# A change to a kernel

A Trainium2 kernel in raw Bass. Each change is traced through the code before it is run; then its result is given, and at the end why.

## The inputs

From the reference program:

~~~python
D_MODEL = 1024
BATCH = 1
SEQ = 256
DEPTH = 4
DEC_BATCH = 8
DEC_SEQ = 8
PAST_LEN = 2048
PAGE_SIZE = 128
N_MIXERS = 4
EPS = 1e-6
CHUNK = 128
D_A = D_MODEL
A_GROUPS = 8
A_GDIM = D_A // A_GROUPS
POOL_WINDOWS = (2, 4, 8, 16)
POOL_GROUPS = len(POOL_WINDOWS)
POOL_GDIM = D_MODEL // POOL_GROUPS
POOL_BUF = max(POOL_WINDOWS) - 1
D_C = D_MODEL
CONV_WIDTH = 31
CONV_BUF = CONV_WIDTH - 1
GDN_HEADS = 8
GDN_DK = 128
GDN_DV = 128
GDN_CONV = 4
GDN_BUF = GDN_CONV - 1
GDN_QKV = GDN_HEADS * (2 * GDN_DK + GDN_DV)
GDN_CHUNK = 64
D_FF = 2816
FFN_CONV = 3
FFN_BUF = FFN_CONV - 1
N_A = (DEPTH + 3) // 4
N_B = (DEPTH + 2) // 4
N_C = (DEPTH + 1) // 4
N_D = DEPTH // 4
kernel_name = 'hybrid_chunkmlp_pool_conformer_gdn_step'
F32 = jnp.float32
~~~

The reference program's inputs, by name, type and shape:

~~~text
x_prompt: float32 [1, 256, 1024]
x_sample: float32 [8, 8, 1024]
state_pool: float32 [1, 8, 15, 1024]
state_conv: float32 [1, 8, 30, 1024]
state_gdn_conv: float32 [1, 8, 3, 3072]
state_gdn_S: float32 [1, 8, 8, 128, 128]
state_ffn_conv: float32 [4, 8, 2, 2816]
norm_mix_g: float32 [4, 1024]
norm_ffn_g: float32 [4, 1024]
norm_final_g: float32 [1024]
a_w_in: float32 [1, 1024, 2048]
a_b_in: float32 [1, 2048]
a_ln_g: float32 [1, 1024]
a_ln_b: float32 [1, 1024]
a_w_s: float32 [1, 8, 128, 128]
a_b_s: float32 [1, 8, 128]
a_w_out: float32 [1, 1024, 1024]
b_w_grp: float32 [1, 4, 256, 256]
b_scale: float32 [1, 1024]
c_w_pw1: float32 [1, 1024, 2048]
c_b_pw1: float32 [1, 2048]
c_w_dw: float32 [1, 31, 1024]
c_b_dw: float32 [1, 1024]
c_ln_g: float32 [1, 1024]
c_ln_b: float32 [1, 1024]
c_w_pw2: float32 [1, 1024, 1024]
c_b_pw2: float32 [1, 1024]
d_w_qkv: float32 [1, 1024, 3072]
d_w_conv: float32 [1, 4, 3072]
d_w_ab: float32 [1, 1024, 16]
d_dt_bias: float32 [1, 8]
d_a_log: float32 [1, 8]
d_w_g: float32 [1, 1024, 1024]
d_o_norm_g: float32 [1, 128]
d_w_out: float32 [1, 1024, 1024]
f_w_up: float32 [4, 1024, 5632]
f_w_dw: float32 [4, 3, 2816]
f_b_dw: float32 [4, 2816]
f_w_down: float32 [4, 2816, 1024]
~~~

## The kernel

This version passes the check below. Parts that the changes do not touch are left out, as marked.

~~~python
from contextlib import ExitStack
import concourse.bass as bass
from concourse import mybir
F32 = mybir.dt.float32
F32R = mybir.dt.float32r
ACT = mybir.ActivationFunctionType
ALU = mybir.AluOpType
P = 128
D = 1024
KT = D // P
SEQ, NB, DEC = 256, 8, 8
NT = SEQ + NB * DEC
DEPTH = 4
DFF = 2816
FT = DFF // P
# ... lines 16 to 18 left out
ARENA = 10984
CONVW = 31
PETAPS = 14
POOLW = (2, 4, 8, 16)
CHUNK = 64
CHUNKS = SEQ // CHUNK
TW = 3 * P
# ... lines 26 to 29 left out
FW, PW, CW, QW = padded(2), padded(15), padded(30), padded(3)
def _columns():
    at, out = 0, {}
# ... lines 33 to 38 left out
COL, NCOL = _columns()
# ... lines 40 to 47 left out
START, _u = {}, 0
for _n, _l, _c, _w in PHASES:
    START[_n, _l] = _u
    _u += _c
UNITS = _u
def cols_of(u):
    for n, l, c, w in PHASES:
        if START[n, l] <= u < START[n, l] + c:
            return w or down_cols(u - START[n, l])
    return 0
# ... lines 58 to 63 stand in the diff
    return h + SEQ
class Steps:
    def __init__(self, eng, sem):
        self.eng, self.sem, self.n, self.off = eng, sem, 0, 0
    def mark(self, ins):
        ins.then_inc(self.sem, 1)
        self.n += 1
    def wait(self, but=0):
        self.eng.wait_ge(self.sem, self.off + (self.n - but))
    def enter(self, b, first, per):
        self.at, self.per = self.n, per
        self.off = b * per
        self.n -= first * per
    def leave(self, first, count):
        self.n += first * self.per
        assert self.n - self.at == self.per, (self.n - self.at, self.per)
        self.n += (count - 1) * self.per
        self.off = 0
def trunk_kernel(nc, t, out, layers=DEPTH):
    ctx = ExitStack()
    with ctx:
        def sb(name, shape, dt=F32):
            return ctx.enter_context(nc.sbuf_tensor(name, shape, dt))
        def sem(name):
            return ctx.enter_context(nc.semaphore(name))
        bank = [ctx.enter_context(nc.psum_tensor(f"bank{i}", [P, 512], F32)) for i in range(8)]
        acc = bank[:4]
        stat = bank[4]
        mixb = bank[5:8]
        raw = [sb(f"raw{i}", [P, UNIT]) for i in range(SLOTS)]
        whi = [sb(f"whi{i}", [P, UNIT], F32R) for i in range(SLOTS)]
# ... lines 95 to 100 stand in the diff
        Hh_spare = nc.alloc_sbuf_tensor_at("Hh_spare", [P, spare], F32, offset=nc.sbuf_base - 4 * spare)
        Hl = sb("Hl", [P, FT * NT], F32R)
        Hl_spare = nc.alloc_sbuf_tensor_at("Hl_spare", [P, spare], F32, offset=nc.sbuf_base - 4 * spare)
        par = sb("par", [P, NCOL])
        R = sb("R", [P, NT])
        sd = sb("sd", [P, NT])
        ssq = sb("ssq", [P, NT])
        sq = [sb(f"sq{i}", [P, TW]) for i in range(2)]
        hbuf = [sb(f"hbuf{i}", [P, NT]) for i in range(2)]
        tmp = [sb(f"tmp{i}", [P, NT]) for i in range(2)]
        tmb = [sb(f"tmb{i}", [P, NT]) for i in range(2)]
# ... lines 112 to 116 left out
        ones = sb("ones", [P, P])
        ident = sb("ident", [P, P])
        eps = sb("eps", [P, 1])
        M = sb("M", [P, ARENA])
        raw_full = [sem(f"raw_full{i}") for i in range(SLOTS)]
        hi_ready, lo_ready, unit_done = sem("hi_ready"), sem("lo_ready"), sem("unit_done")
        half_ready = sem("half_ready")
        evac = sem("psum_evacuated")
        g_hi, g_ready = sem("g_hi"), sem("g_ready")
        sq_ready, ssq_ready = sem("sq_ready"), sem("ssq_ready")
        stat_done, std_ready = sem("stat_done"), sem("std_ready")
        h_mid, h_hi, h_ready = sem("h_mid"), sem("h_hi"), sem("h_ready")
# ... lines 129 to 131 left out
        consts = sem("consts")
        dve_steps = sem("dve_steps")
        ln_sum, ln_stat, ln_std = sem("ln_sum"), sem("ln_stat"), sem("ln_std")
        gelu_done = sem("gelu_done")
        v_ready, vT_done, vtok_ready, mixed = sem("v_ready"), sem("vT_done"), sem("vtok_ready"), sem("mixed")
# ... lines 137 to 142 stand in the diff
        conv_taps, tanh_ready, silu_ready = sem("conv_taps"), sem("tanh_ready"), sem("silu_ready")
        l2sq_ready, l2sums = sem("l2sq_ready"), sem("l2sums")
        qk_ready, qk_hist, qk_tail = sem("qk_ready"), sem("qk_history"), sem("qk_tail")
# ... lines 146 to 156 left out
        y_ready, y_stored, fout, stored = sem("y_ready"), sem("y_stored"), sem("fout"), sem("stored")
        def col(name, i=0):
            at = COL[name] + i if isinstance(i, int) else i + COL[name]
            return par[:, at:at + 1] if isinstance(at, int) else par[:, bass.ds(at, 1)]
        def tile_of(buf, m, width=NT):
            return buf[:, m * width:(m + 1) * width] if isinstance(m, int) else buf[:, bass.ds(m * width, width)]
        def prompt(ap):
            return ap[:, 0:SEQ]
        def sample(ap, b=NB):
            return ap[:, SEQ:NT].rearrange("p (b t) -> p b t", b=b)
        def in_pad(ap, h, first, n):
            at = padded_at(h)
            return ap[:, at:at + NB * (h + DEC)].rearrange("p (b t) -> p b t", b=NB)[:, :, first:first + n]
        def tails(ap, h):
            return ap[:, SEQ - DEC:SEQ - DEC + (NB + 1) * (h + DEC)].rearrange("p (b t) -> p b t", b=NB + 1)[:, :, DEC:DEC + h]
        V3, U3 = M[:, 0:KT * NT], M[:, KT * NT:2 * KT * NT]
        at = 2 * KT * NT
        wsT = M[:, at:at + 1024]
# ... lines 175 to 184 stand in the diff
        diag = [M[:, 7296 + i * PETAPS * P:7296 + (i + 1) * PETAPS * P] for i in range(2)]
        room = [[M, 0, ARENA], [Hh_spare, 0, spare], [Hl_spare, 0, spare]]
# ... lines 187 to 205 left out
        VN = two(CHUNKS * P)
# ... lines 207 to 218 left out
        ftq = [stat[:, 0:QW], mixb[1][:, 0:QW]]
# ... lines 220 to 222 left out
        zeroed = [a[:, NT:TW] for a in (kh + vf)] + VN + VNs + [G1, RW, sq[0][:, NT:TW], sq[1][:, NT:TW]] \
            + [f[:, 0:3] for f in fpad]
# ... lines 225 to 231 stand in the diff
            return ap.rearrange("p (n t) -> p n t", n=3)
        def bcast(ap, n, w):
            return ap.rearrange("p (n t) -> p n t", n=1).to_broadcast([P, n, w])
        def sampled(ap, n=DEC):
            return ap.rearrange("p (b t) -> p b t", b=NB)
# ... lines 237 to 240 left out
        NORMS = 2 * layers
# ... lines 242 to 244 left out
        def _(sp):
            sp.dma_start(par[:, :], t["par"]).then_inc(par_in, 16)
            sp.dma_start(X[:, :], t["x"]).then_inc(x_in, 16)
# ... lines 248 to 302 left out
            for name, l, n, w in phases:
# ... lines 304 to 340 left out
                if name == "f_up" and l == 2:
# ... lines 342 to 345 left out
                    for m in range(KT):
                        z = tile_of(zpad, m, CW)
                        sp.dma_start(out["conv_p"][m], z[:, SEQ:SEQ + 30]).then_inc(stored, 16)
                        sp.dma_start(out["conv_s"][m], in_pad(z, 30, DEC, 30)).then_inc(stored, 16)
# ... lines 350 to 355 left out
                if name == "f_up":
                    if l == 0:
                        sp.wait_ge(unit_done, START["f_up", 0] + 1)
                        sp.dma_start(out["chunk_v"], V3.rearrange("p (m t) -> p m t", t=NT)[:, :, 128:NT])\
                            .then_inc(stored, 16)
                        if layers > 1:
# ... lines 362 to 368 stand in the diff
                            for m in range(KT):
                                sp.dma_start(in_pad(tile_of(zpad, m, CW), 30, 0, 30), t["c_st"][m])\
                                    .then_inc(conv_in, 16)
                if name == "f_down":
                    sp.wait_ge(tail_ready, (l + 1) * FT)
                    sp.dma_start(out["ffn"][l], fnew[:, 0:FT * 18]).then_inc(fout, 16)
            for m in range(KT):
                sp.wait_ge(y_ready, m + 1)
                sp.dma_start(out["y"][:, m * NT:(m + 1) * NT], tile_of(X, m)).then_inc(y_stored, 16)
            sp.wait_ge(y_stored, 16 * KT)
            sp.wait_ge(fout, 16 * layers)
            sp.wait_ge(stored, 16 * (1, 2, 18, GDN_STORED)[layers - 1])
        @block.gpsimd
        def _(pool):
            pool.memset(ones[:, :], 1.0).then_inc(consts, 1)
            pool.memset(eps[:, :], EPS).then_inc(consts, 1)
            pool.memset(ident[:, :], 0.0).then_inc(consts, 1)
            pool.wait_ge(consts, 3)
            pool.affine_select(out=ident[:, :], in_=ident[:, :], compare_op=ALU.not_equal, fill=1.0,
                               base=0, pattern=[[-1, P]], channel_multiplier=1).then_inc(consts, 1)
            for i in range(2):
                pool.memset(fpad[i][:, :], 0.0).then_inc(consts, 1)
            def split_lo(u, k, w):
                pool.wait_ge(hi_ready, u + 1)
                if not isinstance(u, int) or u >= SLOTS:
                    pool.wait_ge(unit_done, u - (SLOTS - 1))
                half = w // P // 2 * P
                pool.tensor_tensor(wlo[k][:, 0:half], raw[k][:, 0:half], whi[k][:, 0:half].bitcast(F32),
                                   ALU.subtract).then_inc(half_ready, 1)
                pool.tensor_tensor(wlo[k][:, half:w], raw[k][:, half:w], whi[k][:, half:w].bitcast(F32),
                                   ALU.subtract).then_inc(lo_ready, 1)
# ... lines 400 to 411 left out
            def gdn_pair(b):
# ... lines 413 to 427 left out
                for x in range(2):
                    h = b * 2 + x
                    pool.wait_ge(sv_done, h + 1)
                    last = sampled(eg[x][:, SEQ:NT])[:, :, DEC - 1:DEC].to_broadcast([P, NB, P])
                    pool.tensor_tensor(sampled(SS[x]), sampled(SS[x]), last, ALU.mult).then_inc(sdec_ready, 1)
                for x in range(2):
                    h = b * 2 + x
                    pool.wait_ge(vns_ready, h + 1)
# ... lines 436 to 441 stand in the diff
                    for k in range(4):
                        split_lo(k, k, w)
                    first = 1
                    pool.wait_ge(mix_in, 48)
                    for ap, width in ((wsT, 128), (wbd, 64)):
                        v = ap.rearrange("p (g i) -> p g i", i=width)
                        pool.affine_select(out=v, in_=v, compare_op=ALU.is_ge, fill=0.0, base=0,
                                           pattern=[[0, KT], [1, width]], channel_multiplier=-1)\
                            .then_inc(consts, 1)
                if name == "d_out":
                    first = 1
                if name == "d_vg":
# ... lines 454 to 458 left out
                    continue
                if name == "c_pw1":
                    pool.wait_ge(par_in, 16)
                    conv_body(0)
# ... lines 463 to 468 stand in the diff
                if name == "d_ab":
                    pool.wait_ge(stored, 16 * 18)
# ... lines 471 to 482 stand in the diff
            def unit(u, k, hh, hl, dst, tiles, start=True, stop=True, ready=None):
                pe.wait_ge(hi_ready, u + 1)
                pe.wait_ge(half_ready, u + 1)
                for n, kt in enumerate(tiles):
                    if n == len(tiles) // 2:
                        pe.wait_ge(lo_ready, u + 1)
                    if ready:
                        pe.wait_ge(ready[0], ready[1] + kt + 1)
                    h, lo = tile_of(hh, kt), tile_of(hl, kt)
                    wh, wl = whi[k][:, n * P:(n + 1) * P], wlo[k][:, n * P:(n + 1) * P]
                    nc.tensor.matmul(dst, wh, h, start=start and n == 0, stop=False)
                    nc.tensor.matmul(dst, wh, lo, start=False, stop=False)
                    ins = nc.tensor.matmul(dst, wl, h, start=False, stop=stop and n == len(tiles) - 1)
                ins.then_inc(unit_done, 1)
            def in_unit(u, k, ready=None):
                if not isinstance(u, int) or u > 2:
                    pe.wait_ge(evac, u - 2)
                unit(u, k, Gh, Gl, acc[k][:, 0:NT], range(KT), ready=ready)
            def norm_stat(e):
                pe.wait_ge(ssq_ready, KT * (e + 1))
                if e == 0:
                    pe.wait_ge(consts, 1)
                nc.tensor.matmul(stat[:, 0:NT], ones[:, :], ssq[:, :], start=True, stop=True).then_inc(stat_done, 1)
            def ln_stat_sum(n):
                pe.wait_ge(ln_sum, n)
# ... lines 508 to 514 stand in the diff
            def more_bodies(name, l, first, end):
                u0 = START[name, l]
                with pe.Fori(first, end) as b:
                    for k in range(4):
                        in_unit(b * 4 + (u0 + k), k)
            def out_phase(name, l, tiles_of):
                u0, h0 = START[name, l], htile(l, False)
                for m in range(KT):
                    pe.wait_ge(evac, u0 + m - 2)
                    unit(u0 + m, m % 4, Hh, Hl, acc[m % 4][:, 0:NT], tiles_of(m), ready=(h_ready, h0))
            def down_phase(l):
                u0, h0 = START["f_down", l], htile(l, True)
                def out_tile(u, i, free, ready=None):
                    pe.wait_ge(evac, free)
                    for q, (a, z) in enumerate(PARTS):
# ... lines 530 to 539 stand in the diff
                down_phase(l)
            first_body("a_in", 0, 0)
            for k in range(4):
                in_unit(4 + k, k)
            in_unit(8, 0)
            in_unit(9, 1)
# ... lines 546 to 551 left out
            pe.wait_ge(consts, 8)
            def v_transposes(g):
# ... lines 554 to 556 left out
                v, dst = tile_of(V3, g), mixb[g % 2]
                nc.tensor.transpose(dst[:, 0:128], v[:, 0:128], ident[:, :])
                nc.tensor.transpose(dst[:, 128:256], v[:, 128:256], ident[:, :])
                nc.tensor.transpose(dst[0:64, 256:384], v[:, 256:320], ident[:, :]).then_inc(vT_done, 1)
            def position_mix(g):
# ... lines 562 to 564 left out
                vt, w, dst = vtok[g % 2], wsT[:, g * 128:(g + 1) * 128], mixb[2]
# ... lines 566 to 571 left out
                if g + 1 < KT:
                    v_transposes(g + 1)
                position_mix(g)
# ... lines 575 to 582 stand in the diff
                def conv_taps_of(m, i):
                    pe.wait_ge(z_ready, m + 1)
                    pe.wait_ge(diag_ready, m + 1)
                    if not isinstance(m, int) or m >= 2:
                        pe.wait_ge(conv_read, m - 1)
                    z, at = tile_of(zpad, m, CW), padded_at(30)
                    zs = z[:, at:at + NB * 38].rearrange("p (b t) -> p b t", b=NB)
                    for part in range(2):
                        for n in range(PETAPS):
                            k = DVETAPS + n
                            src = zs[:, :, k:k + DEC] if part else z[:, k:k + SEQ]
                            dst = sample(mixb[i]) if part else prompt(mixb[i])
# ... lines 595 to 601 stand in the diff
                in_unit(u0 + 3, 3)
                conv_taps_of(0, 0)
                with pe.Fori(1, 4) as b:
# ... lines 605 to 611 left out
                out_phase("c_pw2", 2, lambda m: range(KT))
                ffn(2)
            if layers > 3:
# ... lines 615 to 621 stand in the diff
                    pe.wait_ge(l2sq_ready, n + 1)
                    for c in range(3):
                        at = n + 16 * c
                        dst = mixb[0][:, at:at + 1] if isinstance(at, int) else mixb[0][:, bass.ds(at, 1)]
                        ins = nc.tensor.matmul(dst, sq[i][:, c * P:(c + 1) * P], ones[:, 0:1], start=True, stop=True)
                    ins.then_inc(l2sums, 1)
                def turn(dst, src, n=3, w=P):
                    for c in range(n):
                        ins = nc.tensor.transpose(dst[0:w, c * P:(c + 1) * P], src[:, c * w:(c + 1) * w], ident[:, :])
                    return ins
                u0 = START["d_qk", 3]
                for k in range(4):
                    in_unit(u0 + k, k)
                    if k == 0:
                        pe.wait_ge(ab_v, G_READY)
                        turn(mixb[1], G1).then_inc(ab_t, 1)
# ... lines 638 to 778 left out
        def _(act):
            def split_hi(u, full, k, w):
# ... lines 781 to 783 left out
                nc.scalar.activation(whi[k][:, 0:w], raw[k][:, 0:w], ACT.Copy).then_inc(hi_ready, 1)
            def ahead(u0, b, k, w, body=4):
                s = (k + 2) % 4
                if isinstance(b, int):
                    u = u0 + body * b + k + 2
                    if u < LAST:
                        split_hi(u, 16 * (u // 4 + 1), s, cols_of(u))
                else:
                    split_hi(b * body + (u0 + k + 2), b * (4 * body) + 16 * ((u0 + k + 2) // 4 + 1), s,
                             w or down_cols(k + 2))
# ... lines 794 to 796 left out
            def hidden_hi(t_, kt, i):
                act.wait_ge(h_mid, t_ + 1)
                separate(kt)
                nc.scalar.activation(tile_of(Hh, kt), hbuf[i][:, :], ACT.Copy).then_inc(h_hi, 1)
            def residual(e, m, i, x_ready, value):
                act.wait_ge(x_ready, value)
# ... lines 803 to 809 stand in the diff
            def std(done, value, ready):
                act.wait_ge(done, value)
                nc.scalar.activation(sd[:, :], stat[:, 0:NT], ACT.Sqrt, scale=1.0 / D,
                                     bias=eps[:, 0:1]).then_inc(ready, 1)
            def history(j, i):
                nc.scalar.activation(in_pad(fpad[i], 2, 0, 2), tile_of(fst, j, 16).rearrange("p (b t) -> p b t", b=NB),
                                     ACT.Copy).then_inc(hist_ready, 1)
            def gate_hi(t_, kt, i):
                act.wait_ge(h_mid, t_ + 1)
                separate(kt)
                nc.scalar.activation(tile_of(Hh, kt), mixb[i][:, 0:NT], ACT.Copy).then_inc(h_hi, 1)
            def up_body(l, b, first=False, last=False):
                u0, h0 = START["f_up", l], htile(l, True)
                for i in range(2):
# ... lines 824 to 832 left out
                    nc.scalar.activation(mixb[i][:, 0:FW - 2], mixb[i][:, 0:FW - 2], ACT.Silu,
                                         bias=col("f", j * 4 + (l * FT * 4 + 3))).then_inc(sil_ready, 1)
                    new = tile_of(fnew, j, 18).rearrange("p (b t) -> p b t", b=NB + 1)
                    nc.scalar.activation(new, tails(fpad[i], 2), ACT.Copy).then_inc(tail_ready, 1)
                    if not last:
                        history(j + 2, i)
            def down_body(l, b):
                u0 = START["f_down", l]
                for i in range(2):
# ... lines 842 to 847 stand in the diff
                history(1, 1)
                up_body(l, 0, True)
                with act.Fori(1, 10) as b:
                    up_body(l, b)
# ... lines 852 to 857 stand in the diff
            def out_phase(name, l, split=0):
                u0 = START[name, l]
                for m in range(KT):
                    if m >= split:
                        ahead(u0, 0, m, 0)
                    residual(2 * l + 1, m, m % 2, evac, u0 + m + 1)
            act.wait_ge(par_in, 16)
            act.wait_ge(consts, 2)
# ... lines 866 to 869 left out
            for n in range(16):
# ... lines 871 to 873 left out
                act.wait_ge(evac, n + 1)
                nc.scalar.activation(tile_of(V3 if n < 8 else U3, n % 8), tmp[n % 2][:, :],
                                     ACT.Gelu_apprx_tanh, bias=col("a_b", (8 + n) % 16)).then_inc(gelu_done, 1)
            std(ln_stat, 2, ln_std)
            for g in range(KT):
# ... lines 879 to 882 left out
                nc.scalar.activation(vtok[g % 2][0:64, 256:384], mixb[g % 2][0:64, 256:384], ACT.Copy)\
                    .then_inc(vtok_ready, 1)
                if g >= 1:
                    hidden_hi(g - 1, g - 1, (g - 1) % 2)
            hidden_hi(7, 7, 1)
# ... lines 888 to 897 stand in the diff
                def glu_body(b, first=False):
                    for i in range(2):
                        m = b * 2 + i
                        ahead(u0, b, 2 * i, UNIT)
                        if first and i == 0:
                            std(stat_done, 5, std_ready)
                        ahead(u0, b, 2 * i + 1, UNIT)
                        act.wait_ge(evac, b * 4 + (u0 + 2 * i + 2))
                        separate(m)
                        nc.scalar.activation(tmb[i][:, :], tmb[i][:, :], ACT.Sigmoid,
                                             bias=col("c_b1", m * 2 + 1)).then_inc(sig_ready, 1)
# ... lines 909 to 913 left out
                for m in range(KT):
                    h0 = htile(2, False)
# ... lines 916 to 922 left out
            if layers > 3:
# ... lines 924 to 992 left out
                def gdn_pair(b):
# ... lines 994 to 1017 left out
                    for x in range(2):
                        act.wait_ge(osum_done, b * 2 + (x + 1))
                        nc.scalar.activation(sq[x][:, 0:NT], bank[4 * x + 2][:, 0:NT], ACT.Sqrt, scale=1.0 / P,
                                             bias=eps[:, 0:1]).then_inc(osd_ready, 1)
# ... lines 1022 to 1027 left out
                act.wait_ge(stored, 16 * GDN_STORED)
# ... lines 1029 to 1031 left out
        def _(dve):
            S = Steps(dve, dve_steps)
            vec = nc.vector
            def hidden_lo(t_, kt, i):
                dve.wait_ge(h_hi, t_ + 1)
# ... lines 1037 to 1043 stand in the diff
                                             op1=ALU.subtract).then_inc(g_ready, 1)
                dve.wait_ge(sq_ready, m + (e * KT + 1))
                if first:
                    vec.tensor_copy(ssq[:, :], sq[i][:, 0:NT]).then_inc(ssq_ready, 1)
                else:
                    dve.wait_ge(ssq_ready, m + e * KT)
                    vec.tensor_tensor(ssq[:, :], ssq[:, :], sq[i][:, 0:NT], ALU.add).then_inc(ssq_ready, 1)
            def factor(ready, value):
                dve.wait_ge(ready, value)
                S.mark(vec.reciprocal(R[:, :], sd[:, :]))
                S.wait()
            def gate_lo(t_, kt, i):
                dve.wait_ge(h_hi, t_ + 1)
                vec.tensor_tensor(tile_of(Hl, kt), mixb[i][:, 0:NT], tile_of(Hh, kt).bitcast(F32),
                                  ALU.subtract).then_inc(h_ready, 1)
# ... lines 1059 to 1083 left out
                u0, h0 = START["f_up", l], htile(l, True)
# ... lines 1085 to 1097 left out
            def down_body(l, b, first=False):
                u0 = START["f_down", l]
                for i in range(2):
                    m = b * 2 + i
                    dve.wait_ge(unit_done, b * 8 + (u0 + 4 * i + 4))
                    vec.tensor_tensor(tile_of(X, m), acc[i][:, 0:NT], tile_of(X, m), ALU.add).then_inc(evac, 4)
                    residual(2 * l + 2, m, i, first and i == 0)
# ... lines 1105 to 1117 left out
            def out_phase(name, l, add):
                u0 = START[name, l]
                for m in range(KT):
                    dve.wait_ge(unit_done, u0 + m + 1)
                    add(m, acc[m % 4][:, 0:NT], tile_of(X, m)).then_inc(evac, 1)
                    residual(2 * l + 1, m, m % 2, m == 0)
# ... lines 1124 to 1167 left out
            for g in range(KT):
# ... lines 1169 to 1175 left out
                if g >= 1:
                    S.wait()
# ... lines 1178 to 1180 left out
                vec.tensor_tensor(sample(tmp[g % 2]), sample(mixb[2]),
                                  bs[:, 0:DEC].rearrange("p (n t) -> p n t", n=1).to_broadcast([P, NB, DEC]),
                                  ALU.add).then_inc(mix_read, 1)
                dve.wait_ge(mix_read, g + 1)
                if g >= 2:
                    dve.wait_ge(h_ready, g - 1)
                vec.tensor_tensor(hbuf[g % 2][:, :], tmp[g % 2][:, :], tile_of(U3, g), ALU.mult).then_inc(h_mid, 1)
                hidden_lo(g, g, g % 2)
# ... lines 1189 to 1238 stand in the diff
                        u = b * 4 + (u0 + 2 * i)
                        dve.wait_ge(unit_done, u + 1)
                        if not first:
                            dve.wait_ge(z_ready, m - 1)
                        vec.tensor_tensor(tmp[i][:, :], acc[2 * i][:, 0:NT], R[:, :], ALU.mult).then_inc(evac, 1)
                        dve.wait_ge(unit_done, u + 2)
                        vec.tensor_tensor(tmb[i][:, :], acc[2 * i + 1][:, 0:NT], R[:, :], ALU.mult).then_inc(evac, 1)
# ... lines 1246 to 1250 left out
                        vec.scalar_tensor_tensor(out=zs[:, :, 30:38], in0=sample(tmp[i]), scalar=col("c_b1", m * 2),
                                                 in1=sample(tmb[i]), op0=ALU.add, op1=ALU.mult).then_inc(z_ready, 1)
                        dve.wait_ge(z_ready, m + 1)
                        S.wait()
# ... lines 1255 to 1520 left out
                vec.scalar_tensor_tensor(out=x, in0=x, scalar=col("gain", 8 * KT + m), in1=R[:, :],
                                         op0=ALU.mult, op1=ALU.mult).then_inc(y_ready, 1)
# ... lines 1523 to 1541 left out
    inv = np.zeros((4, 16), np.float32)
    for g, w in enumerate(POOLW):
        inv[g] = 1.0 / np.minimum(np.arange(16) + 1, w)
# ... lines 1545 to 1560 left out
    par = np.zeros((P, NCOL), np.float32)
# ... lines 1562 to 1642 left out
~~~

## The check

Each version is built for the chip and then run in the instruction-level simulator with its race detector on. The run must end, and the outputs must be finite and agree with the reference within bounds. A version can fail by a data race, a semaphore race, a deadlock, NaN or inf, wrong values, a read of memory that it has not written, or a refusal by the build. The simulator fills memory that was never written with NaN and refuses most reads of bytes that still belong to an earlier tile. The race detector takes semaphore waits and drains, with what follows from them, as order. Queue order serves between TensorE's matmuls and transposes, except in the row-tile case below; on another engine it does not order a compute instruction's write after an earlier compute instruction's read, whatever the distance. It also counts as data races, when nothing orders them, two engines on one PSUM bank and 32-partition quadrant, reads included; two matmuls from different row tiles of one tiling mode into one bank and quadrant; and two Pool instructions in which different Q7 cores both read or both write the same 16 partitions, the cores being counted from each operand's start partition. A wait on an engine's compute instruction covers its earlier compute instructions. Most reads of SBUF or PSUM bytes last written under another tensor's name are refused, padding included.

## Change 1, to the kernel above

~~~diff
--- before.py
+++ after.py
@@ -58,6 +58,8 @@
 def down_cols(k):
     a, b = PARTS[k % 4]
     return (b - a) * P
+def gains(e):
+    return KT * (e - (e > 2))
 def htile(layer, ffn):
     return layer * (KT + FT) + (KT if ffn else 0)
 def padded_at(h):
@@ -95,6 +97,7 @@
         wlo = [sb(f"wlo{i}", [P, UNIT], F32R) for i in range(SLOTS)]
         X = sb("X", [P, KT * NT])
         Gh = sb("Gh", [P, KT * NT], F32R)
+        Gf = nc.alloc_sbuf_tensor_at("Gf", [P, KT * NT], F32, offset=nc.sbuf_base - 4 * KT * NT)
         Gl = sb("Gl", [P, KT * NT], F32R)
         Hh = sb("Hh", [P, FT * NT], F32R)
         spare = (FT - KT) * NT
@@ -137,6 +140,10 @@
         mix_read = sem("mix_read")
         sig_ready, z_ready, ca_done = sem("sig_ready"), sem("z_ready"), sem("ca_done")
         conv_in, pool_in = sem("conv_in"), sem("pool_in")
+        band_steps, band_ready, band_scaled = sem("band_steps"), sem("band_ready"), sem("band_scaled")
+        x_turned, xT_ready, p_turned, pT_ready = sem("x_turned"), sem("xT_ready"), sem("p_turned"), sem("pT_ready")
+        colsum_done, colstd_ready, pooled = sem("colsum_done"), sem("colstd_ready"), sem("pooled")
+        r_ready, pool_state = sem("r_ready"), sem("pool_state")
         diag_ready, conv_done, conv_read = sem("diag_ready"), sem("conv_done"), sem("conv_read")
         gdn_in, rows_stored, rows_in = sem("gdn_in"), sem("rows_stored"), [sem("rows_in0"), sem("rows_in1")]
         states_in = [sem("states_in0"), sem("states_in1")]
@@ -175,10 +182,20 @@
         wbd = M[0:64, at + 1024:at + 1536]
         bsb = M[:, at + 1536:at + 2560]
         vtok = [M[:, at + 2560 + 384 * i:at + 2560 + 384 * (i + 1)] for i in range(2)]
-        hp = [M[:, PW * i:PW * (i + 1)] for i in range(2)]
-        lv = [M[:, PW * (2 + i):PW * (3 + i)] for i in range(2)]
-        pst = M[:, 4 * PW:4 * PW + KT * NB * 15]
-        pnew = M[:, 4 * PW + KT * NB * 15:4 * PW + KT * (2 * NB + 1) * 15]
+        pst = M[:, 0:KT * NB * 15]
+        pnew = M[:, KT * NB * 15:KT * (2 * NB + 1) * 15]
+        at = KT * (2 * NB + 1) * 15
+        xT = [M[:, at + TW * m:at + TW * (m + 1)] for m in range(KT)]
+        at += KT * TW
+        pstT = M[0:NB * 15, at:at + KT * P]
+        at += KT * P
+        BW = 2 * P + 16 + 2 * NB * DEC
+        band = [M[:, at + BW * g:at + BW * (g + 1)] for g in range(4)]
+        at += 4 * BW
+        bandr = [M[:, at + BW * g:at + BW * (g + 1)] for g in range(4)]
+        at += 4 * BW
+        rcol = M[:, at:at + 4]
+        BAND0, BAND1, BANDN, BANDO = 0, P + 16, 2 * P + 16, 2 * P + 16 + NB * DEC
         Z3 = M[:, 0:KT * NT]
         zpad = M[:, KT * NT:KT * NT + KT * CW]
         DVETAPS = CONVW - PETAPS
@@ -225,7 +242,7 @@
         scr_g = nc.dram_tensor("scr_g", [HEADS, 2, NT], F32).ap()
         scr_n = nc.dram_tensor("scr_n", [2 * HEADS, NT], F32).ap()
         GDN_STORED = 18 + 1 + 2 * HEADS
-        ZEROS = 11 + len(zeroed)
+        ZEROS = 9 + len(zeroed)
         BETA, GC, KDEC, EG = 0, 32, 64, 96
         C_BETA, C_GC, C_KDEC, C_EG, C_BEG = (HEADS * i for i in range(5))
         def tile3(ap):
@@ -362,7 +379,7 @@
                             sp.wait_ge(stored, 16)
                             sp.dma_start(pst, t["b_st"]).then_inc(pool_in, 16)
                     if l == 1:
-                        sp.wait_ge(unit_done, START["f_up", 1] + 1)
+                        sp.wait_ge(pool_state, 3)
                         sp.dma_start(out["pool"], pnew).then_inc(stored, 16)
                         if layers > 2:
                             sp.wait_ge(stored, 32)
@@ -436,6 +453,57 @@
                     pool.tensor_tensor(sampled(VX[x]), bcast(VNs[x], NB, P),
                                        mseq.rearrange("p (b t) -> p b t", t=1).to_broadcast([P, NB, P]),
                                        ALU.mult).then_inc(vx_ready, 1)
+            def pooling_bands(g):
+                w, B = POOLW[g], band[g]
+                x, y = B[:, BAND0:BAND1], B[:, BAND1:BANDN]
+                n, o = B[0:64, BANDN:BANDO], B[0:120, BANDO:BW]
+                G.mark(pool.memset(B[:, 16:BW], 1.0 / w))
+                G.mark(pool.tensor_copy(B[:, 0:16], par[:, COL["inv"] + 16 * g:COL["inv"] + 16 * g + 16]))
+                G.wait()
+                G.mark(pool.affine_select(out=x, in_=x, compare_op=ALU.is_ge, fill=0.0, base=0,
+                                          pattern=[[1, P + 16]], channel_multiplier=-1))
+                G.mark(pool.affine_select(out=y, in_=y, compare_op=ALU.is_ge, fill=0.0, base=0,
+                                          pattern=[[1, P]], channel_multiplier=-1))
+                n3, o3 = sampled(n), sampled(o)
+                G.mark(pool.affine_select(out=n3, in_=n3, compare_op=ALU.is_ge, fill=0.0, base=0,
+                                          pattern=[[DEC, NB], [1, DEC]], channel_multiplier=-1))
+                G.mark(pool.affine_select(out=o3, in_=o3, compare_op=ALU.is_ge, fill=0.0, base=w - 16,
+                                          pattern=[[-15, NB], [-1, DEC]], channel_multiplier=1))
+                G.wait()
+                G.mark(pool.affine_select(out=x, in_=x, compare_op=ALU.is_ge, fill=0.0, base=w - 1,
+                                          pattern=[[-1, P + 16]], channel_multiplier=1))
+                G.mark(pool.affine_select(out=y, in_=y, compare_op=ALU.is_ge, fill=0.0, base=w - 1,
+                                          pattern=[[-1, P]], channel_multiplier=1))
+                G.mark(pool.affine_select(out=n3, in_=n3, compare_op=ALU.is_ge, fill=0.0, base=0,
+                                          pattern=[[-DEC, NB], [0, DEC]], channel_multiplier=1))
+                pool.affine_select(out=o3, in_=o3, compare_op=ALU.is_ge, fill=0.0, base=14,
+                                   pattern=[[15, NB], [0, DEC]], channel_multiplier=-1).then_inc(band_ready, 1)
+                G.wait()
+                G.mark(pool.affine_select(out=n3, in_=n3, compare_op=ALU.is_ge, fill=0.0, base=w - 1,
+                                          pattern=[[-DEC, NB], [-1, DEC]], channel_multiplier=1))
+                pool.tensor_tensor(x[:, 0:P], x[:, 0:P], ident[:, :], ALU.subtract).then_inc(band_ready, 1)
+                pool.tensor_tensor(y, y, ident[:, :], ALU.subtract).then_inc(band_ready, 1)
+                G.wait()
+                pool.tensor_tensor(n, n, ident[0:64, 0:64], ALU.subtract).then_inc(band_ready, 1)
+            def pool_states():
+                pool.wait_ge(r_ready, 1)
+                pool.wait_ge(pool_in, 16)
+                pool.wait_ge(g_hi, KT * 3)
+                x = Gf[:, :].rearrange("p (m t) -> p m t", t=NT)
+                new = pnew.rearrange("p (m t) -> p m t", t=135)
+                old = pst.rearrange("p (m b t) -> p m b t", b=NB, t=15)
+                pool.tensor_tensor(new[:, :, 0:15], x[:, :, SEQ - 15:SEQ], R[:, SEQ - 15:SEQ]
+                                   .rearrange("p (m t) -> p m t", m=1).to_broadcast([P, KT, 15]),
+                                   ALU.mult).then_inc(pool_state, 1)
+                for b in range(NB):
+                    ins = pool.tensor_tensor(new[:, :, 22 + 15 * b:30 + 15 * b], x[:, :, SEQ + DEC * b:SEQ + DEC * (b + 1)],
+                                             R[:, SEQ + DEC * b:SEQ + DEC * (b + 1)]
+                                             .rearrange("p (m t) -> p m t", m=1).to_broadcast([P, KT, DEC]), ALU.mult)
+                ins.then_inc(pool_state, 1)
+                for b in range(NB):
+                    ins = pool.tensor_copy(new[:, :, 15 + 15 * b:22 + 15 * b], old[:, :, b, 8:15])
+                ins.then_inc(pool_state, 1)
+            G = Steps(pool, band_steps)
             for name, l, n, w in phases:
                 u0, first = START[name, l], 0
                 if name == "a_in":
@@ -463,6 +531,20 @@
                     with pool.Fori(1, 4) as b:
                         conv_body(b)
                     continue
+                if name == "f_down" and l == 0:
+                    pool.wait_ge(stored, 16)
+                    for b in range(n // 4):
+                        for k in range(4):
+                            split_lo(b * 4 + u0 + k, k, down_cols(k))
+                        if b in (1, 3, 5, 6):
+                            pooling_bands((1, 3, 5, 6).index(b))
+                    continue
+                if name == "b_grp":
+                    for k in range(4):
+                        if k == 2:
+                            pool_states()
+                        split_lo(u0 + k, k, w)
+                    first = 1
                 with pool.Fori(first, n // 4) as b:
                     for k in range(4):
                         split_lo(b * 4 + (u0 + k), k, w or down_cols(k))
@@ -471,12 +553,9 @@
                     pool.wait_ge(std_ready, 7)
                     for ap in zeroed:
                         pool.memset(ap, 0.0).then_inc(consts, 1)
-                if name == "f_up" and l in (0, 1) and l + 1 < layers:
-                    pool.wait_ge(stored, 16 * (l + 1))
-                    if l == 0:
-                        for i in range(2):
-                            pool.memset(hp[i][:, 0:15], 0.0).then_inc(consts, 1)
-                    else:
+                if name == "f_up" and l == 1 and l + 1 < layers:
+                    pool.wait_ge(stored, 32)
+                    if True:
                         pool.memset(zpad.rearrange("p (m c) -> p m c", c=CW)[:, :, 0:30], 0.0).then_inc(consts, 1)
         @block.tensor
         def _(pe):
@@ -508,7 +587,7 @@
                 nc.tensor.matmul(stat[:, 0:NT], ones[:, :], ssq[:, :], start=True, stop=True).then_inc(ln_stat, 1)
             def first_body(name, l, e):
                 u0 = START[name, l]
-                in_unit(u0, 0, (g_ready, KT * e))
+                in_unit(u0, 0, (g_ready, gains(e)))
                 norm_stat(e)
                 for k in range(1, 4):
                     in_unit(u0 + k, k)
@@ -530,10 +609,51 @@
                         unit(u + q, q, Hh, Hl, acc[i][:, 0:NT], range(a, z), q == 0, q == 3, ready)
                 out_tile(u0, 0, u0 - 3, (h_ready, h0))
                 out_tile(u0 + 4, 1, u0)
+                if l == 0:
+                    for m in range(2, KT):
+                        out_tile(u0 + 4 * m, m % 2, u0 + 4 * (m - 1))
+                        if m == KT - 1:
+                            turn_pool_state()
+                        turn_x(m - 2)
+                    turn_x(KT - 2)
+                    turn_x(KT - 1)
+                    return
                 with pe.Fori(1, 4) as b:
                     for i in range(2):
                         u = b * 8 + (u0 + 4 * i)
                         out_tile(u, i, u - 4)
+            def turn_x(m):
+                pe.wait_ge(g_hi, 2 * KT + m + 1)
+                if m >= 2:
+                    pe.wait_ge(xT_ready, m - 1)
+                x, dst = tile_of(Gf, m), mixb[m % 2]
+                nc.tensor.transpose(dst[:, 0:128], x[:, 0:128], ident[:, :])
+                nc.tensor.transpose(dst[:, 128:256], x[:, 128:256], ident[:, :])
+                nc.tensor.transpose(dst[0:64, 256:384], x[:, 256:320], ident[:, :]).then_inc(x_turned, 1)
+            def turn_pool_state():
+                pe.wait_ge(pool_in, 16)
+                for m in range(KT):
+                    ins = nc.tensor.transpose(acc[2 + m // 4][0:120, m % 4 * P:(m % 4 + 1) * P], tile_of(pst, m, 120), ident[:, :])
+                ins.then_inc(p_turned, 1)
+            def column_sums():
+                pe.wait_ge(ssq_ready, KT * 3)
+                nc.tensor.matmul(mixb[2][:, 0:1], ssq[:, 0:128], ones[:, 0:1], start=True, stop=True)
+                nc.tensor.matmul(mixb[2][:, 1:2], ssq[:, 128:256], ones[:, 0:1], start=True, stop=True)
+                nc.tensor.matmul(mixb[2][0:64, 2:3], ssq[:, 256:320], ones[:, 0:1], start=True, stop=True).then_inc(colsum_done, 1)
+            def pool_tile(m):
+                g, dst = m // 2, mixb[m % 2]
+                B, C, px = bandr[g], band[g], pstT[:, m * P:(m + 1) * P]
+                pe.wait_ge(xT_ready, KT)
+                pe.wait_ge(pT_ready, 2)
+                pe.wait_ge(band_scaled, 3 * (g + 1))
+                if m >= 2:
+                    pe.wait_ge(h_ready, htile(1, False) + m - 1)
+                nc.tensor.matmul(dst[:, 128:256], xT[m][:, 128:256], B[:, BAND1:BANDN], start=True, stop=False)
+                nc.tensor.matmul(dst[:, 128:144], xT[m][:, 0:128], B[:, 128:144], start=False, stop=True)
+                nc.tensor.matmul(dst[:, 0:128], xT[m][:, 0:128], B[:, 0:128], start=True, stop=True)
+                nc.tensor.matmul(dst[:, 256:320], px, C[0:120, BANDO:BW], start=True, stop=False)
+                nc.tensor.matmul(dst[:, 256:320], xT[m][0:64, 256:384], B[0:64, BANDN:BANDO], start=False, stop=True)\
+                    .then_inc(pooled, 1)
             def ffn(l):
                 first_body("f_up", l, 2 * l + 1)
                 more_bodies("f_up", l, 1, 11)
@@ -575,8 +695,17 @@
             out_phase("a_out", 0, lambda m: range(KT))
             ffn(0)
             if layers > 1:
+                column_sums()
                 norm_stat(2)
-                out_phase("b_grp", 1, lambda m: (m // 2 * 2, m // 2 * 2 + 1))
+                u0 = START["b_grp", 1]
+                pool_tile(0)
+                pool_tile(1)
+                for m in range(KT):
+                    if m + 2 < KT:
+                        pool_tile(m + 2)
+                    pe.wait_ge(evac, u0 + m - 2)
+                    unit(u0 + m, m % 4, Hh, Hl, acc[m % 4][:, 0:NT], (m // 2 * 2, m // 2 * 2 + 1),
+                         ready=(h_ready, htile(1, False)))
                 ffn(1)
             if layers > 2:
                 u0 = START["c_pw1", 2]
@@ -595,7 +724,7 @@
                             ins = nc.tensor.matmul(dst, diag[i][:, n * P:(n + 1) * P], src,
                                                    start=n == 0, stop=n == PETAPS - 1)
                     ins.then_inc(conv_done, 1)
-                in_unit(u0, 0, (g_ready, KT * 4))
+                in_unit(u0, 0, (g_ready, gains(4)))
                 norm_stat(4)
                 in_unit(u0 + 1, 1)
                 in_unit(u0 + 2, 2)
@@ -615,7 +744,7 @@
                 u0 = START["d_ab", 3]
                 pe.wait_ge(evac, u0)
                 for q in range(4):
-                    unit(u0 + q, q, Gh, Gl, acc[0][:, 0:NT], range(2 * q, 2 * q + 2), q == 0, q == 3, (g_ready, 48))
+                    unit(u0 + q, q, Gh, Gl, acc[0][:, 0:NT], range(2 * q, 2 * q + 2), q == 0, q == 3, (g_ready, gains(6)))
                 norm_stat(6)
                 pe.wait_ge(consts, ZEROS)
                 def l2_sum(n, i):
@@ -803,7 +932,10 @@
                 if not isinstance(m, int) or e * KT + m >= 2:
                     act.wait_ge(ssq_ready, m + (e * KT - 1))
                 separate(m)
-                if e < NORMS:
+                if e == 2:
+                    nc.scalar.activation(tile_of(Gf, m), tile_of(X, m), ACT.Copy,
+                                         scale=col("gain", m + e * KT)).then_inc(g_hi, 1)
+                elif e < NORMS:
                     nc.scalar.activation(tile_of(Gh, m), tile_of(X, m), ACT.Copy,
                                          scale=col("gain", m + e * KT)).then_inc(g_hi, 1)
                 nc.scalar.activation(sq[i][:, 0:NT], tile_of(X, m), ACT.Square).then_inc(sq_ready, 1)
@@ -842,6 +974,17 @@
                     for q in range(4):
                         ahead(u0, b, 4 * i + q, 0, 8)
                     residual(2 * l + 2, b * 2 + i, i, evac, b * 8 + (u0 + 4 * i + 4))
+                    if l == 0 and 2 * b + i >= 2:
+                        if 2 * b + i == KT - 1:
+                            act.wait_ge(p_turned, 1)
+                            for c in range(2):
+                                nc.scalar.activation(pstT[:, 512 * c:512 * (c + 1)], acc[2 + c][0:120, :],
+                                                     ACT.Copy).then_inc(pT_ready, 1)
+                        x_columns(2 * b + i - 2)
+            def x_columns(m):
+                act.wait_ge(x_turned, m + 1)
+                nc.scalar.activation(xT[m][:, 0:256], mixb[m % 2][:, 0:256], ACT.Copy)
+                nc.scalar.activation(xT[m][0:64, 256:384], mixb[m % 2][0:64, 256:384], ACT.Copy).then_inc(xT_ready, 1)
             def ffn(l):
                 act.wait_ge(fst_in, 16 * (l + 1))
                 history(0, 0)
@@ -852,6 +995,12 @@
                 up_body(l, 10, last=True)
                 gate_hi(htile(l, True) + FT - 1, FT - 1, 1)
                 down_body(l, 0)
+                if l == 0:
+                    for b in range(1, 4):
+                        down_body(l, b)
+                    x_columns(KT - 2)
+                    x_columns(KT - 1)
+                    return
                 with act.Fori(1, 3) as b:
                     down_body(l, b)
                 down_body(l, 3)
@@ -888,10 +1037,23 @@
             out_phase("a_out", 0)
             ffn(0)
             if layers > 1:
+                act.wait_ge(colsum_done, 1)
+                nc.scalar.activation(rcol[:, 0:2], mixb[2][:, 0:2], ACT.Sqrt, scale=1.0 / D, bias=eps[:, 0:1])
+                nc.scalar.activation(rcol[0:64, 2:3], mixb[2][0:64, 2:3], ACT.Sqrt, scale=1.0 / D, bias=eps[0:64, 0:1])\
+                    .then_inc(colstd_ready, 1)
                 std(stat_done, 3, std_ready)
+                u0 = START["b_grp", 1]
+                def pooled_hi(m):
+                    act.wait_ge(pooled, m + 1)
+                    nc.scalar.activation(tile_of(Hh, m), mixb[m % 2][:, 0:NT], ACT.Copy).then_inc(h_hi, 1)
+                pooled_hi(0)
+                pooled_hi(1)
+                act.wait_ge(pool_state, 2)
                 for m in range(KT):
-                    hidden_hi(htile(1, False) + m, m, m % 2)
-                out_phase("b_grp", 1)
+                    if m + 2 < KT:
+                        pooled_hi(m + 2)
+                    ahead(u0, 0, m, 0)
+                    residual(3, m, m % 2, evac, u0 + m + 1)
                 ffn(1)
             if layers > 2:
                 u0 = START["c_pw1", 2]
@@ -1037,7 +1199,7 @@
                 vec.tensor_tensor(tile_of(Hl, kt), hbuf[i][:, :], tile_of(Hh, kt).bitcast(F32),
                                   ALU.subtract).then_inc(h_ready, 1)
             def residual(e, m, i, first):
-                if e < NORMS:
+                if e < NORMS and e != 2:
                     dve.wait_ge(g_hi, m + (e * KT + 1))
                     vec.scalar_tensor_tensor(out=tile_of(Gl, m), in0=tile_of(X, m), scalar=col("gain", m + e * KT),
                                              in1=tile_of(Gh, m).bitcast(F32), op0=ALU.mult,
@@ -1189,50 +1351,40 @@
             out_phase("a_out", 0, plain_add)
             ffn(0)
             if layers > 1:
-                factor(std_ready, 3)
-                dve.wait_ge(pool_in, 16)
-                dve.wait_ge(consts, 10)
-                h0, at = htile(1, False), padded_at(15)
+                dve.wait_ge(colstd_ready, 1)
+                S.mark(vec.reciprocal(rcol[:, 0:2], rcol[:, 0:2]))
+                S.mark(vec.reciprocal(rcol[0:64, 2:3], rcol[0:64, 2:3]))
+                dve.wait_ge(band_ready, 16)
+                S.wait()
+                for g in range(4):
+                    B, C = band[g], bandr[g]
+                    vec.tensor_scalar(C[:, BAND0:BAND1], B[:, BAND0:BAND1], rcol[:, 0:1], None, ALU.mult).then_inc(band_scaled, 1)
+                    vec.tensor_scalar(C[:, BAND1:BANDN], B[:, BAND1:BANDN], rcol[:, 1:2], None, ALU.mult).then_inc(band_scaled, 1)
+                    vec.tensor_scalar(C[0:64, BANDN:BANDO], B[0:64, BANDN:BANDO], rcol[0:64, 2:3], None, ALU.mult)\
+                        .then_inc(band_scaled, 1)
+                dve.wait_ge(std_ready, 3)
+                vec.reciprocal(R[:, :], sd[:, :]).then_inc(r_ready, 1)
+                h0, u0 = htile(1, False), START["b_grp", 1]
+                def pooled_lo(m):
+                    dve.wait_ge(h_hi, h0 + m + 1)
+                    vec.tensor_tensor(tile_of(Hl, m), mixb[m % 2][:, 0:NT], tile_of(Hh, m).bitcast(F32),
+                                      ALU.subtract).then_inc(h_ready, 1)
+                pooled_lo(0)
+                pooled_lo(1)
                 for m in range(KT):
-                    i, w = m % 2, POOLW[m // 2]
-                    h_, x, g = hp[i], tile_of(X, m), col("gain", 2 * KT + m)
-                    S.wait()
-                    S.mark(vec.tensor_copy(in_pad(h_, 15, 0, 15), tile_of(pst, m, 120).rearrange("p (b t) -> p b t", b=NB)))
-                    S.mark(vec.scalar_tensor_tensor(out=h_[:, 15:at], in0=prompt(x), scalar=g, in1=prompt(R),
-                                                    op0=ALU.mult, op1=ALU.mult))
-                    S.mark(vec.scalar_tensor_tensor(out=in_pad(h_, 15, 15, DEC), in0=sample(x), scalar=g, in1=sample(R),
-                                                    op0=ALU.mult, op1=ALU.mult))
-                    S.wait()
-                    new = tile_of(pnew, m, 135)
-                    S.mark(vec.tensor_copy(new[:, 0:15], h_[:, SEQ:SEQ + 15]))
-                    S.mark(vec.tensor_copy(new[:, 15:135].rearrange("p (b t) -> p b t", b=NB), in_pad(h_, 15, DEC, 15)))
-                    src, size, n = h_, 2, 0
-                    while size <= w:
-                        dst = lv[n % 2]
-                        S.mark(vec.tensor_tensor(dst[:, size - 1:PW], src[:, size - 1:PW],
-                                                 src[:, size - 1 - size // 2:PW - size // 2], ALU.add))
-                        S.wait()
-                        src, size, n = dst, size * 2, n + 1
-                    hb = hbuf[i]
-                    dve.wait_ge(h_ready, h0 + m - 1)
-                    S.mark(vec.tensor_tensor(tmb[0][:, 0:16], src[:, 15:31], par[:, COL["inv"] + 16 * (m // 2):COL["inv"] + 16 * (m // 2) + 16], ALU.mult))
-                    S.mark(vec.scalar_tensor_tensor(out=hb[:, 16:SEQ], in0=src[:, 31:at], scalar=1.0 / w, in1=h_[:, 31:at],
-                                                    op0=ALU.mult, op1=ALU.subtract))
-                    S.mark(vec.scalar_tensor_tensor(out=sample(hb), in0=in_pad(src, 15, 15, DEC), scalar=1.0 / w,
-                                                    in1=in_pad(h_, 15, 15, DEC), op0=ALU.mult, op1=ALU.subtract))
-                    S.wait()
-                    vec.tensor_tensor(hb[:, 0:16], tmb[0][:, 0:16], h_[:, 15:31], ALU.subtract).then_inc(h_mid, 1)
-                    if m >= 1:
-                        hidden_lo(h0 + m - 1, m - 1, 1 - i)
-                hidden_lo(h0 + 7, 7, 1)
-                out_phase("b_grp", 1, lambda m, ps, x: vec.scalar_tensor_tensor(
-                    out=x, in0=ps, scalar=col("b_scale", m), in1=x, op0=ALU.mult, op1=ALU.add))
+                    if m + 2 < KT:
+                        pooled_lo(m + 2)
+                    x = tile_of(X, m)
+                    dve.wait_ge(unit_done, u0 + m + 1)
+                    vec.scalar_tensor_tensor(out=x, in0=acc[m % 4][:, 0:NT], scalar=col("b_scale", m), in1=x,
+                                             op0=ALU.mult, op1=ALU.add).then_inc(evac, 1)
+                    residual(3, m, m % 2, m == 0)
                 ffn(1)
             if layers > 2:
                 factor(std_ready, 5)
                 u0, at = START["c_pw1", 2], padded_at(30)
                 dve.wait_ge(conv_in, 16 * KT)
-                dve.wait_ge(consts, 11)
+                dve.wait_ge(consts, 9)
                 def glu_body(b, first=False):
                     for i in range(2):
                         m = b * 2 + i
~~~

### Trace

1. Hunks in order.
   - `gains(e)`: a new count for `g_ready`.
   - `Gf`: an F32 alias over `Gh`.
   - Eleven new semaphores.
   - `M` is re-cut into pst, pnew, xT, pstT, band, bandr and rcol; hp and lv go.
   - ZEROS is 9 + len.
   - SP waits on `pool_state` 3.
   - Pool gets `pooling_bands`, `pool_states`, unrolled f_down 0 and a split b_grp; the hp memsets go.
   - PE gets `turn_x`, `turn_pool_state`, `column_sums` and `pool_tile`, with a rewritten b_grp.
   - ACT writes `Gf` at e == 2, runs `x_columns`, and uses `pooled_hi` in place of `hidden_hi`.
   - DVE skips Gl at e == 2, scales the bands, and uses `pooled_lo` in place of the pooling loop. The consts wait becomes 9.

2. Space in M. pst is 0:960, pnew 960:2040, xT 2040:5112, pstT 5112:6136, band (BW = 256+16+128 = 400) 6136:7736, bandr 7736:9336, rcol 9336:9340. ARENA is 10984, so it fits. `Gf` takes no new bytes: 10240 bytes ending at the base just after `Gh`.

3. Does xT[0] (2040:2424) overwrite V3 (0:2560) while the chunk_v DMA reads it? Pool does `pool.wait_ge(stored, 16)` before the first split_lo of f_down 0. PE's out_tile waits for that lo_ready, turn_x(0) follows on PE, and ACT waits on x_turned. The DMA is ordered before the write.

4. Band contents. For x, the kept cells satisfy p <= t <= p+w-1, with the first 16 columns from `inv`. For n, `p-8b >= 0` and `8b+t-p` between 0 and w-1 keep one sequence's window. For o, `p-15b-t+w-16 >= 0` and `14+15b-p >= 0`; with w = 2, t = 0 this keeps j = 14 only, the newest past row. Identity is subtracted in x, y and n. Each in-place step on the same bytes has a `G.wait()` between. band_ready gains 4 per g, 16 in all, matching `wait_ge(band_ready, 16)`; band_scaled gains 3 per g, matching `3 * (g + 1)`.

5. consts: 3 memsets, 1 select, 2 fpad and 2 masks make 8; zpad makes 9. The waits of 8, 9 and ZEROS agree.

6. g_ready: e = 0, 1 give 16, e = 2 gives none, so e = 3 starts at 16 = gains(3), e = 4 at 24 and e = 6 at 40. g_hi is still raised at e == 2, so `m + (e * KT + 1)` stays right for e = 3.

7. Are turn_x and x_columns free of a PSUM clash? PE's turn_x(0) writes mixb[0] after out_tile(0), which waited for all 22 h_ready of the gate tiles, so gate_hi and gate_lo have read it. Middle trip, m = 4: PE waits xT_ready 3, meaning xT[2] has been copied from mixb[0]. Last trip, m = 7: xT_ready 6. ACT makes copies 0..5 at tiles 2..7, then 6 and 7, the order PE uses. At tile 7, `p_turned` comes before turn_x(5) on both sides. Banks acc[2] and acc[3] are idle in f_down, and pool_tile(0) waits pT_ready 2 before b_grp writes them.

8. pool_tile accumulation: 128:256 starts, 128:144 adds with bits set, and then 0:128 starts. The Trainium skill's PSUM page says such a start clears bits over the bank but not data, and 128:256 is already complete. 256:320 starts and then adds. The sums are kept. Reuse of mixb waits `h_ready >= 8+22+m-1`, which is pooled_lo(m-2).

9. Does `Gf` get overwritten early? ACT waits `pool_state` 2 before residual(3), so Pool's reads of Gf and R are over; PE's reads ended before x_turned. Pool's r_ready depends on norm_stat(2) and std, through colstd_ready on `column_sums` and ACT's rcol activations, and through band_ready on Pool's own bands, which Pool made earlier, in f_down 0; hi_ready for b_grp units 0 and 1 was raised by f_down's `ahead`. No cycle arises there.

10. The removed DVE code carried waits and increments, among them waits on pool_in, consts 10 and h_ready, and, in its loop, the increment `vec.tensor_tensor(hb[:, 0:16], ...).then_inc(h_mid, 1)`, once per m, 8 in all. Does anything replace that increment? `pooled_hi` waits `pooled` and raises h_hi; `pooled_lo` waits h_hi and raises h_ready; pool_tile raises `pooled`. None raises h_mid. So h_hi and h_ready keep their totals, and h_mid loses 8.

11. Who still counts on it? `gate_hi` has `act.wait_ge(h_mid, t_ + 1)`, and after its up bodies ffn has `gate_hi(htile(l, True) + FT - 1, FT - 1, 1)`. For l = 0 that is 8+22-1 = 29, a wait for 30, met by 8 (position mix, printed) plus 22 gate tiles. For l = 1, htile(1, True) = 30+8 = 38, so t_ = 59 and the wait is for 60. Before the change the supply was 30+8+22 = 60. Now it is 30+22 = 52.

12. Could the stop come even earlier? If the gate tiles use t_ from h0 = 38, the first waits h_mid >= 39, while the first gate of layer 1 brings it to 31. DVE's `gate_lo` waits `h_hi >= t_ + 1`, which only ACT raises, so DVE stops within a couple of tiles and evac stops with it. The DVE lines of up_body that raise h_mid are left out, but the hunks do not alter them, and the layer 0 balance fixes them at one per tile. The `htile` function is also unchanged. No line in the diff offsets h_mid.

13. Other neighbours. rcol: the two reciprocals are marked and `S.wait()` precedes the scaling. R: written after std_ready 3 and read by Pool after r_ready. sd: its next ACT write follows pool_state 2, hence the reciprocal. ssq: its next write follows std_ready 3, which covers both column_sums and norm_stat. The new operands are legal: Pool touches SBUF only, and the new ACT and DVE reads of PSUM are fp32.

14. Weighing. The layouts, bands and new handshakes hold up to the end of b_grp. The missing eight increments of h_mid leave ACT in ffn(1) waiting for a count that cannot be reached, on every schedule. Forecast: the kernel hangs in the second feed-forward.

Verdict before the run: it deadlocks (chance of passing: 4 in 100).

### Result

The version deadlocked.

~~~text
DeadlockException: Deadlock detected!
simulate(): machine quiescent with 7 timeline(s) still parked — deadlock:
  Core 0: ACT waits for DVE, DVE waits for ACT.
  The program has branches, so an instruction said to be still to come may never run.
  Core 0: ACT is stuck at I-9144 (Activation, kernel.py:952): h_mid (Sem115) is 31 and must be >= 39. DVE I-11546 (TensorTensor, kernel.py:1244) would add 1, but comes 6 instructions after I-11527, where DVE is stuck; 22 more instructions would add to it.
  Core 0: DVE is stuck at I-11527 (TensorTensor, kernel.py:1219): h_hi (Sem116) is 38 and must be >= 39. ACT I-9144 (Activation, kernel.py:952) would add 1, but ACT is stuck at it; 29 more instructions would add to it.
  Core 0: PE is stuck at I-4301 (EventSemaphore, just before kernel.py:572): hi_ready (Sem104) is 113 and must be >= 114. ACT I-9147 (Activation, kernel.py:913) would add 1, but comes 2 instructions after I-9144, where ACT is stuck; 154 more instructions would add to it.
  Core 0: PL is stuck at I-1594 (RegisterAlu, just before kernel.py:413): hi_ready (Sem104) is 113 and must be >= 114. ACT I-9147 (Activation, kernel.py:913) would add 1, but comes 2 instructions after I-9144, where ACT is stuck; 154 more instructions would add to it.
  Core 0: SP is stuck at I-341 (EventSemaphore, just before kernel.py:279): half_ready (Sem107) is 113 and must be >= 114. PL I-1588 (TensorTensor, kernel.py:413) adds 1 on each pass of its loop, and PL is stuck in that loop at I-1594; 59 more instructions would add to it.
~~~

## Trying a fix

Steps 10 to 12 found it: ACT waits for h_mid 39 and holds 31, exactly eight short, which leaves DVE at h_hi 39. A repair can supply eight increments before ffn(1); DVE's first rcol reciprocal can carry them, so left-out absolute counts stay valid too.

~~~diff
--- before.py
+++ after.py
@@ -1353,5 +1353,5 @@
             if layers > 1:
                 dve.wait_ge(colstd_ready, 1)
-                S.mark(vec.reciprocal(rcol[:, 0:2], rcol[:, 0:2]))
+                vec.reciprocal(rcol[:, 0:2], rcol[:, 0:2]).then_inc(h_mid, KT)
                 S.mark(vec.reciprocal(rcol[0:64, 2:3], rcol[0:64, 2:3]))
                 dve.wait_ge(band_ready, 16)
~~~

DVE raises h_mid from 30 to 38 after colstd_ready, hence after ACT's last layer 0 wait; pooled_hi does not read it, and the first gate brings 39. The second reciprocal stays marked, so S.wait() covers the first, and Steps counts one mark fewer consistently. The remaining risk is a fault in layers 2 or 3 hidden by the hang, such as reuse of M by zpad or diag; the printed unit waits appear to order that. Chance of passing: 83 in 100.

The patched version passed the check.

The run confirms that eight increments on DVE's first `rcol` reciprocal close the gap through all four layers, and that `S.wait()` on the second still covers the first; the patched version was not run on a chip. The patch cures the fault and adds no wait. Supplying the increments was not the only possible repair: lowering every later `h_mid` wait by eight would balance the count as well. It gives up only the per-tile meaning of `h_mid` in layer 1's pooling: the count jumps by `KT` before any pooled tile exists, while `pooled` carries that handshake.

## Why change 1 failed

`h_mid` is one running count over all hidden tiles, and its waits are absolute: `act.wait_ge(h_mid, t_ + 1)`, with `t_` taken from `htile`. As long as the waits stay as they are, each phase that `htile` counts therefore has to raise it once per tile in total, whoever needs the signal; otherwise the later waits have to be lowered, as `gains` does for `g_ready`. Before the change the pooling loop's last write did so. The rule comes from the code's own arithmetic. A chip would hang too: the Trainium skill's page on debugging hangs lists unsatisfiable semaphore waits as a cause. That is not run.

The trace in hindsight. The forecast before the change was run was right, and steps 10 to 12 decided it. One count in step 1 is false: the diff adds twelve semaphores, not eleven, which does not touch the forecast. Step 12 rested on left-out lines for the DVE increment per gate tile; the message bears that out, and it confirms step 10's claim that `h_hi` keeps its total. The patched version keeps the bands, `Gf`, the re-cut `M` and the other handshakes, and it passed, so none of them fails the check.

To carry over. When a change replaces a stage that shared a running semaphore with later stages, total each semaphore's increments across the removed and added lines, and compare them with the absolute values that later phases still wait for.
